# RG-LRU gate branch: turning the gate projection to channel-major by 16-bit-plane DMA transposes instead of TensorE transposes, with regrouped gate columns

A Trainium2 kernel in Tile, reviewed for correctness before it was run.

## The reference

~~~python
import jax, jax.numpy as jnp
from jax import lax
import numpy as np
D_MODEL = 1024
BATCH = 1
SEQ = 256
DEPTH = 2
N_A_LAYERS = DEPTH // 2
N_B_LAYERS = DEPTH - N_A_LAYERS
D_FF = 2816
D_RNN = 1344
N_LRU_BLOCKS = 16
LRU_BLOCK = D_RNN // N_LRU_BLOCKS
CONV_WIDTH = 4
LRU_C = 8.0
N_HEADS = 16
HEAD_DIM = 64
D_ATTN = N_HEADS * HEAD_DIM
Q_BLOCK = 128
EPS = 1e-6
kernel_name = "yoco_rglru_forgetting_attention_macaron"
def rms_norm(x, g):
    xf = x.astype(jnp.float32)
    y = xf * lax.rsqrt(jnp.mean(xf * xf, axis=-1, keepdims=True) + EPS)
    return (y * g.astype(jnp.float32)).astype(x.dtype)
def swiglu(x, w_gate, w_up, w_down):
    return (jax.nn.silu(x @ w_gate) * (x @ w_up)) @ w_down
def causal_depthwise_conv(x, w, b):
    S = x.shape[1]
    xp = jnp.pad(x, ((0, 0), (CONV_WIDTH - 1, 0), (0, 0)))
    y = b
    for k in range(CONV_WIDTH):
        y = y + xp[:, k:k + S] * w[k]
    return y
def rg_lru(x, w_a, b_a, w_x, b_x, lam):
    Bn, S, _ = x.shape
    xb = x.reshape(Bn, S, N_LRU_BLOCKS, LRU_BLOCK)
    r = jax.nn.sigmoid(jnp.einsum('bsnc,ncd->bsnd', xb, w_a).reshape(Bn, S, D_RNN) + b_a)
    i = jax.nn.sigmoid(jnp.einsum('bsnc,ncd->bsnd', xb, w_x).reshape(Bn, S, D_RNN) + b_x)
    log_a = -LRU_C * r.astype(jnp.float32) * jax.nn.softplus(-lam.astype(jnp.float32))
    a = jnp.exp(log_a)
    u = jnp.sqrt(-jnp.expm1(2.0 * log_a)) * (i * x).astype(jnp.float32)
    def combine(c1, c2):
        a1, b1 = c1
        a2, b2 = c2
        return a1 * a2, a2 * b1 + b2
    _, h = lax.associative_scan(combine, (a, u), axis=1)
    return h.astype(x.dtype)
def recurrent_block(x, w_in, conv_w, conv_b, w_a, b_a, w_x, b_x, lam, w_out):
    gx = x @ w_in
    gate, rec = gx[..., :D_RNN], gx[..., D_RNN:]
    rec = causal_depthwise_conv(rec, conv_w, conv_b)
    rec = rg_lru(rec, w_a, b_a, w_x, b_x, lam)
    return (jax.nn.gelu(gate) * rec) @ w_out
def shared_kv(h, g, w_kv, w_f, b_f):
    Bn, S, _ = h.shape
    hn = rms_norm(h, g)
    kv = (hn @ w_kv).reshape(Bn, S, 2, N_HEADS, HEAD_DIM)
    k = kv[:, :, 0].transpose(0, 2, 1, 3)
    v = kv[:, :, 1].transpose(0, 2, 1, 3)
    log_f = jax.nn.log_sigmoid((hn @ w_f + b_f).astype(jnp.float32))
    c = jnp.cumsum(log_f, axis=1).transpose(0, 2, 1)
    return k, v, c
def forgetting_attention(xq, w_q, w_o, k, v, c):
    Bn, S, _ = xq.shape
    q = (xq @ w_q).reshape(Bn, S, N_HEADS, HEAD_DIM).transpose(0, 2, 1, 3) * (HEAD_DIM ** -0.5)
    outs = []
    for blk in range(S // Q_BLOCK):
        q0 = blk * Q_BLOCK
        end = q0 + Q_BLOCK
        logits = jnp.einsum('bhqd,bhkd->bhqk', q[:, :, q0:end], k[:, :, :end]).astype(jnp.float32)
        logits = logits + c[:, :, q0:end, None] - c[:, :, None, :end]
        qpos = q0 + jnp.arange(Q_BLOCK)
        kpos = jnp.arange(end)
        logits = jnp.where(kpos[None, :] <= qpos[:, None], logits, -jnp.inf)
        p = jax.nn.softmax(logits, axis=-1).astype(v.dtype)
        outs.append(jnp.einsum('bhqk,bhkd->bhqd', p, v[:, :, :end]))
    o = jnp.concatenate(outs, axis=2).transpose(0, 2, 1, 3).reshape(Bn, S, D_ATTN)
    return o @ w_o
def setup_inputs(seed: int = 0) -> dict:
    key = jax.random.key(seed)
    ks = iter(jax.random.split(key, 40))
    f32 = jnp.float32
    def nrm(shape, fan_in):
        return jax.random.normal(next(ks), shape, f32) * (fan_in ** -0.5)
    def gain(shape):
        return 1.0 + 0.05 * jax.random.normal(next(ks), shape, f32)
    def small(shape):
        return 0.02 * jax.random.normal(next(ks), shape, f32)
    L, NA, NB = DEPTH, N_A_LAYERS, N_B_LAYERS
    x = jax.random.normal(next(ks), (BATCH, SEQ, D_MODEL), f32)
    u = jax.random.uniform(next(ks), (NA, D_RNN), f32, minval=0.9, maxval=0.999)
    a0 = u ** (1.0 / LRU_C)
    rg_lambda = jnp.log(a0) - jnp.log1p(-a0)
    return {
        "x": x,
        "ffn1_pre_g": gain((L, D_MODEL)),
        "ffn1_w_gate": nrm((L, D_MODEL, D_FF), D_MODEL),
        "ffn1_w_up": nrm((L, D_MODEL, D_FF), D_MODEL),
        "ffn1_w_down": nrm((L, D_FF, D_MODEL), D_FF),
        "ffn1_post_g": gain((L, D_MODEL)),
        "mix_pre_g": gain((L, D_MODEL)),
        "mix_post_g": gain((L, D_MODEL)),
        "ffn2_pre_g": gain((L, D_MODEL)),
        "ffn2_w_gate": nrm((L, D_MODEL, D_FF), D_MODEL),
        "ffn2_w_up": nrm((L, D_MODEL, D_FF), D_MODEL),
        "ffn2_w_down": nrm((L, D_FF, D_MODEL), D_FF),
        "ffn2_post_g": gain((L, D_MODEL)),
        "rg_w_in": nrm((NA, D_MODEL, 2 * D_RNN), D_MODEL),
        "rg_conv_w": nrm((NA, CONV_WIDTH, D_RNN), CONV_WIDTH),
        "rg_conv_b": small((NA, D_RNN)),
        "rg_w_a": nrm((NA, N_LRU_BLOCKS, LRU_BLOCK, LRU_BLOCK), LRU_BLOCK),
        "rg_b_a": small((NA, D_RNN)),
        "rg_w_x": nrm((NA, N_LRU_BLOCKS, LRU_BLOCK, LRU_BLOCK), LRU_BLOCK),
        "rg_b_x": small((NA, D_RNN)),
        "rg_lambda": rg_lambda,
        "rg_w_out": nrm((NA, D_RNN, D_MODEL), D_RNN),
        "kv_norm_g": gain((D_MODEL,)),
        "w_kv": nrm((D_MODEL, 2 * D_ATTN), D_MODEL),
        "w_fgate": nrm((D_MODEL, N_HEADS), D_MODEL),
        "b_fgate": jax.random.uniform(next(ks), (N_HEADS,), f32, minval=1.0, maxval=4.0),
        "attn_w_q": nrm((NB, D_MODEL, D_ATTN), D_MODEL),
        "attn_w_o": nrm((NB, D_ATTN, D_MODEL), D_ATTN),
    }
def reference(x, ffn1_pre_g, ffn1_w_gate, ffn1_w_up, ffn1_w_down, ffn1_post_g,
              mix_pre_g, mix_post_g,
              ffn2_pre_g, ffn2_w_gate, ffn2_w_up, ffn2_w_down, ffn2_post_g,
              rg_w_in, rg_conv_w, rg_conv_b, rg_w_a, rg_b_a, rg_w_x, rg_b_x, rg_lambda, rg_w_out,
              kv_norm_g, w_kv, w_fgate, b_fgate, attn_w_q, attn_w_o):
    h = x
    k = v = c = None
    for layer in range(DEPTH):
        if layer == N_A_LAYERS:
            k, v, c = shared_kv(h, kv_norm_g, w_kv, w_fgate, b_fgate)
        f = swiglu(rms_norm(h, ffn1_pre_g[layer]), ffn1_w_gate[layer], ffn1_w_up[layer], ffn1_w_down[layer])
        h = h + 0.5 * rms_norm(f, ffn1_post_g[layer])
        hn = rms_norm(h, mix_pre_g[layer])
        if layer < N_A_LAYERS:
            j = layer
            m = recurrent_block(hn, rg_w_in[j], rg_conv_w[j], rg_conv_b[j], rg_w_a[j], rg_b_a[j],
                                rg_w_x[j], rg_b_x[j], rg_lambda[j], rg_w_out[j])
        else:
            j = layer - N_A_LAYERS
            m = forgetting_attention(hn, attn_w_q[j], attn_w_o[j], k, v, c)
        h = h + rms_norm(m, mix_post_g[layer])
        f = swiglu(rms_norm(h, ffn2_pre_g[layer]), ffn2_w_gate[layer], ffn2_w_up[layer], ffn2_w_down[layer])
        h = h + 0.5 * rms_norm(f, ffn2_post_g[layer])
    return h
_drawn_inputs = setup_inputs
def setup_inputs(seed=0):
    import zlib
    import numpy as np
    out = dict(_drawn_inputs(seed))
    spreads = {}
    factors = {'rg_b_a': 8.0, 'rg_b_x': 8.0}
    for name, (base, spread) in spreads.items():
        noise = np.random.default_rng([zlib.crc32(name.encode()), seed]).standard_normal(out[name].shape)
        drawn = base * np.exp(spread * noise) if base else spread * noise
        out[name] = __import__('jax').numpy.asarray(drawn.astype(out[name].dtype))
    for name, factor in factors.items():
        out[name] = (out[name] * factor).astype(out[name].dtype)
    return out
~~~

## The kernel before

This version passed the check below.

Parts that the change does not touch are left out, as marked.

~~~python
import math
from contextlib import ExitStack
import concourse.bass as bass
import concourse.tile as tile
from concourse import mybir
from concourse.masks import make_identity
from concourse._compat import with_exitstack
F32 = mybir.dt.float32
F32R = mybir.dt.float32r
BF16 = mybir.dt.bfloat16
U16 = mybir.dt.uint16
AF = mybir.ActivationFunctionType
ALU = mybir.AluOpType
AX = mybir.AxisListType
P = 128
D = 1024
S = 256
DFF = 2816
DRNN = 1344
BLK = 84
RT = 126
NRT = 11
NH = 16
HD = 64
EPS = 1e-6
RAW = 5
WB = 9
LAG = 7
MID = 4
NEG = -1e30
LOAD = 1.9
LATE = 4.0
SHARE = 0.8
def width(i):
    return RT if i < 10 else BLK
@with_exitstack
def trunk_kernel(ctx: ExitStack, tc: tile.TileContext, A: dict, out: bass.AP):
# ... lines 38 to 40 left out
    cpool = ctx.enter_context(tc.tile_pool(name="const", bufs=1))
    wpool = ctx.enter_context(tc.tile_pool(name="w", bufs=1))
    hpool = ctx.enter_context(tc.tile_pool(name="h", bufs=1))
    spool = ctx.enter_context(tc.tile_pool(name="small", bufs=4))
    psum = ctx.enter_context(tc.tile_pool(name="psum", bufs=1, space=bass.MemoryType.PSUM))
    dram = ctx.enter_context(tc.tile_pool(name="dram", bufs=1, space=bass.MemoryType.DRAM))
# ... lines 47 to 50 left out
    def mmbank():
        return psum.tile([P, 512], F32, tag="mm", name=nm("mm"), bufs=4)
    def gtbank():
        return psum.tile([P, 512], F32, tag="gt", name=nm("gt"), bufs=2)
    def trbank():
        return psum.tile([P, 512], F32, tag="tr", name=nm("tr"), bufs=2)
# ... lines 57 to 61 left out
    purse = [0.0]
    def defer(n, fn):
        pend.append([n, fn])
    def tick():
# ... lines 66 to 73 left out
        while queue and purse[0] > 0:
            cost, _, fn = queue.pop(0)
            purse[0] -= cost
            fn()
    def flush(key):
        n = max([i for i, q in enumerate(queue) if q[1] == key], default=-1)
        with tc.high_priority():
            for _ in range(n + 1):
                queue.pop(0)[2]()
    h = [hpool.tile([P, D], F32, tag=f"h{t}", name=f"h{t}") for t in range(2)]
    def load_h(t, a, b, q=nc.sync):
        q.dma_start(h[t][:, a * P:b * P], A["x"][0, t * P:(t + 1) * P, a * P:b * P])
    grow0 = spool.tile([P, 512], F32, tag="junk", name="grow0", bufs=1)[:16, :P]
    nc.scalar.dma_start(grow0, A["ffn1_pre_g"].rearrange("l (k p) -> (l k) p", p=P))
    ident = cpool.tile([P, P], F32, name="ident")
    make_identity(nc, ident)
    identr = cpool.tile([P, P], F32R, name="identr")
    nc.vector.tensor_copy(identr, ident)
    mhalf = cpool.tile([P, 1], F32, name="mhalf")
    nc.gpsimd.memset(mhalf, -0.5)
    warm = cpool.tile([P, 1], F32, name="warm")
    nc.scalar.activation(warm, mhalf, AF.Silu)
    def keep_busy(n):
        ps = trbank()
        for _ in range(n):
            nc.tensor.matmul(ps, nc.const_aps.tensor(1.0, (P, P), BF16), nc.const_aps.tensor(1.0, (P, 512), BF16),
                             start=True, stop=True)
    gT = cpool.tile([P, 56], F32, name="gT")
    def gains_T(rows, n, c):
        tp = trbank()
        nc.tensor.transpose(tp[:, :n], rows, ident[:n, :n])
        nc.vector.tensor_scalar(gT[:, c:c + n], tp[:, :n], 32.0, None, ALU.mult)
    GI = {("ffn1", 0): 0, ("ffn1", 1): 8, ("mix", 0): 16, ("mix", 1): 24,
          ("ffn2", 0): 32, ("ffn2", 1): 40, "kv": 48}
    xhi = hpool.tile([P, 8, S], F32R, name="xhi")
    xlo = hpool.tile([P, 8, S], F32R, name="xlo")
    def main_x(t, k):
        return xhi[:, k, t * P:(t + 1) * P], xlo[:, k, t * P:(t + 1) * P]
    def main_dest(gi, t):
        return (gi, xhi[:, :, t * P:(t + 1) * P], xlo[:, :, t * P:(t + 1) * P])
    class Unit:
        pass
    def new_raw():
        return wpool.tile([P, 1024], F32, tag="raw", name=nm("raw"), bufs=RAW)
    def load_raw(src, parts, n, pieces=1):
        v = new_raw()[:parts, :n]
        if len(src.shape) == 3:
            a, m = src.shape[1] // pieces, n // pieces
            for c in range(pieces):
                nc.sync.dma_start(v[:, c * m:(c + 1) * m].rearrange("p (a b) -> p a b", a=a),
                                  src[:, c * a:(c + 1) * a, :])
        else:
            nc.sync.dma_start(v, src)
        return v
    def split(rawv, parts, n, pieces=1, pin=False):
        u = Unit()
        hi = wpool.tile([P, 1024], F32R, tag="whi", name=nm("whi"), bufs=WB)
        lo = wpool.tile([P, 1024], F32R, tag="wlo", name=nm("wlo"), bufs=WB)
        m = n // pieces
        for c in range(0, n, m):
            up = nc.scalar.activation(hi[:parts, c:c + m], rawv[:, c:c + m], AF.Copy)
            if settled[0] or pin:
                tc.keep_in_program_order(up)
                settled[0] = False
            nc.vector.tensor_tensor(lo[:parts, c:c + m], rawv[:, c:c + m], hi[:parts, c:c + m].bitcast(F32), ALU.subtract)
        u.hi, u.lo = hi[:parts, :n], lo[:parts, :n]
        return u
    def mm3(ps, xh, xl, wh, wl, first, last):
        tensor_work(3 * wh.shape[1])
        nc.tensor.matmul(ps, xh, wh, start=first, stop=False)
        nc.tensor.matmul(ps, xh, wl, start=False, stop=False)
        nc.tensor.matmul(ps, xl, wh, start=False, stop=last)
    def mm3w(ps, wh, wl, xh, xl, first, last):
        tensor_work(3 * xh.shape[1])
        nc.tensor.matmul(ps, wh, xh, start=first, stop=False)
        nc.tensor.matmul(ps, wh, xl, start=False, stop=False)
        nc.tensor.matmul(ps, wl, xh, start=False, stop=last)
    def rstd_of(ss, n, f=1.0, add=nc.gpsimd):
        v = spool.tile([P, 1], F32, tag="nv", name=nm("nv"))
        add.tensor_scalar(v, ss[:, 0:1], ss[:, 1:2] if n == 2 else 0.0, D * EPS * f * f, ALU.add, ALU.add)
        r = spool.tile([P, 1], F32, tag="rstd", name=nm("rstd"), bufs=8)
        nc.gpsimd.tensor_tensor(r, v, mhalf, ALU.pow)
        return r
    def square_sum(src, acc, f=1.0):
        junk = spool.tile([P, D], BF16, tag="junk", name=nm("junk"), bufs=1)
        nc.scalar.activation(junk[:, :src.shape[1]], src, AF.Square, scale=f, accum_out=acc)
    def new_ss():
        return spool.tile([P, 2], F32, tag="ss", name=nm("ss"))
    def to_tp(src, n):
        tp = gtbank()
        for j in range(4):
            nc.tensor.transpose(tp[:, j * P:(j + 1) * P], src[:, n * 512 + j * P:n * 512 + (j + 1) * P], ident)
        return tp
    def x_upper(tp, dest, n):
        gi, xh, xl = dest
        xg = hpool.tile([P, 4, P], F32, tag="t1", name=nm("xg"), bufs=2)
        g = gT[:, gi + 4 * n:gi + 4 * n + 4].unsqueeze(2).to_broadcast([P, 4, P])
        nc.vector.tensor_tensor(xg, tp.rearrange("p (a b) -> p a b", a=4), g, ALU.mult)
        nc.scalar.activation(xh[:, 4 * n:4 * n + 4, :], xg, AF.Copy)
        return xg
    def x_lower(xg, dest, n):
        gi, xh, xl = dest
        nc.vector.tensor_tensor(xl[:, 4 * n:4 * n + 4, :], xg, xh[:, 4 * n:4 * n + 4, :].bitcast(F32), ALU.subtract)
    def to_x(tps, dest):
        with tc.high_priority():
            xg = [x_upper(tps[n], dest, n) for n in range(2)]
            for n in range(2):
                x_lower(xg[n], dest, n)
    def to_x_tiles(tps, dest):
        gi, xh, xl = dest
        def operands(k):
            return tps[k // 4][:, k % 4 * P:(k % 4 + 1) * P], gT[:, gi + k:gi + k + 1]
        with tc.high_priority():
            for k in range(8):
                src, g = operands(k)
                nc.scalar.activation(xh[:, k, :], src, AF.Copy, scale=g)
            for k in range(8):
                src, g = operands(k)
                nc.vector.scalar_tensor_tensor(xl[:, k, :], src, g, xh[:, k, :].bitcast(F32), ALU.mult, ALU.subtract)
    rs = [None, None]
    settled = [False]
# ... lines 195 to 198 left out
    def enter(t, dests, pf, gb, half, last=False, normed=False, wait=3):
        f = 1.0 / 16 if half else 1.0 / 32
        ss = new_ss()
        t1 = []
        urgent = tc.high_priority()
        urgent.__enter__()
        for n in range(2):
            square_sum(pf[n], ss[:, n:n + 1], f)
        for n in range(2):
            if n == 1 and last:
                r = rstd_of(ss, 2, f, nc.vector)
            t1.append(hpool.tile([P, 512], F32, tag="t1", name=nm("t1"), bufs=2))
            nc.vector.tensor_tensor(t1[n], pf[n], gb[:, n * 512:(n + 1) * 512], ALU.mult)
        if not last:
            r = rstd_of(ss, 2, f)
        sp, aq = nc.sync, nc.scalar
        pieces = [(n * 512, 512, None) for n in range(2)]
        if last:
            pieces = ([(0, 1024, sp)] if t == 0 else
                      [(0, 256, sp), (256, 256, aq), (512, 256, sp), (768, 256, aq)])
        for c, m, q in pieces:
            hn = h[t][:, c:c + m]
            for a in range(c, c + m, 512):
                n = min(m, 512)
                nc.vector.scalar_tensor_tensor(h[t][:, a:a + n], t1[a // 512][:, a % 512:a % 512 + n], r[:, 0:1],
                                               h[t][:, a:a + n], ALU.mult, ALU.add)
            if last:
# ... lines 226 to 229 left out
        def inputs():
            tps = [to_tp(h[t], n) for n in range(2)]
            for dest in dests:
                to_x(tps, dest)
            stat(t)
        def norm():
            with tc.high_priority():
                normed_x()
        def normed_x():
# ... lines 239 to 243 left out
            for n in range(2):
                hn.append(hpool.tile([P, 512], F32, tag="t1", name=nm("hn"), bufs=2))
# ... lines 246 to 258 left out
        else:
            defer(wait, inputs)
    def gain_bcast(src):
        gb = hpool.tile([P, D], F32, tag="gb", name=nm("gb"), bufs=1)
# ... lines 263 to 268 left out
    OPEN = 4
# ... lines 270 to 298 left out
    def run(n, lag_in=LAG, lag_out=LAG):
        s = state["a"]
        while state["b"] < n:
# ... lines 302 to 308 left out
            else:
                slot(1, b)
                state["b"] += 1
    def proj_items(w, c0, nn, get_x, post, nk=8):
        kper = min(1024 // nn, 4)
        acc = {}
        for k0 in range(0, nk, kper):
            kn = min(kper, nk - k0)
            def fetch(k0=k0, kn=kn, pieces=1):
                return load_raw(w[k0 * P:(k0 + kn) * P, c0:c0 + nn].rearrange("(k p) n -> p k n", p=P), P, kn * nn, pieces)
            def prep(fetch=fetch, kn=kn):
                return split(fetch(), P, kn * nn)
            def work(t, u, k0=k0, kn=kn, i=len(items)):
                if i < OPEN:
                    if k0 + kn == nk:
# ... lines 324 to 340 left out
            items.append((prep, work))
    def pair_items(wa, wb, c0, nn, get_x, post):
        acc = {}
        for k0 in range(0, 8, 2):
# ... lines 345 to 391 left out
    def ffn_items(pool_of, wg, wu, wd, post_g, next_dests, last=False, normed=False):
# ... lines 393 to 395 left out
        def hid_tiles(t):
            if t not in hid:
                hid[t] = (pool_of().tile([P, 22, P], F32R, tag=f"hhi{t}", name=nm("hhi"), bufs=1),
                          pool_of().tile([P, 22, P], F32R, tag=f"hlo{t}", name=nm("hlo"), bufs=1))
            return hid[t]
        def post_gate(c0, nn):
            def f(t, ps):
                s = pool_of().tile([P, 512], F32, tag="sil", name=nm("sil"), bufs=2)
# ... lines 404 to 406 left out
        def post_up(c0, nn):
            def f(t, ps):
                hh, hl = hid_tiles(t)
                s = sil[t][:, :nn]
                pr = pool_of().tile([P, 512], F32, tag="prod", name=nm("prod"), bufs=2)
                nc.vector.scalar_tensor_tensor(pr[:, :nn], ps, rs[t][:, 0:1], s, ALU.mult, ALU.mult)
                halves = hpool.tile([P, 512], F32, tag="t1", name=nm("pl"), bufs=2).bitcast(U16)[:, :2 * nn]
# ... lines 414 to 416 left out
                defer(2, lambda: hidden_T(halves, turned, hh, hl))
            def hidden_T(halves, turned, hh, hl):
                m, k0 = nn // P, c0 // P
                keep = tc.keep_in_program_order
                keep(nc.sync.dma_start(turned, halves, transpose=True))
                hv = hh[:, k0:k0 + m, :].rearrange("p a b -> p (a b)")
                lv = hl[:, k0:k0 + m, :].rearrange("p a b -> p (a b)")
                def join():
                    nc.gpsimd.tensor_copy(halves.rearrange("p (f h) -> p h f", h=2),
                                          turned.rearrange("p (h a) b -> p h (a b)", h=2))
# ... lines 427 to 430 left out
                defer(3, join)
                defer(7, parts)
            return f
        i0 = len(items)
        for i in range(5):
            proj_items(wg, i * 512, 512, main_x, post_gate(i * 512, 512))
            proj_items(wu, i * 512, 512, main_x, post_up(i * 512, 512))
        last_up = post_up(2560, 256)
        def post_both(t, pg, pu):
            post_gate(2560, 256)(t, pg)
            last_up(t, pu)
        pair_items(wg, wu, 2560, 256, main_x, post_both)
        def load_gb():
            box["gb"] = gain_bcast(post_g)
        ahead(i0 + 24, load_gb)
        def post_down(t, accs):
            enter(t, next_dests(t), accs, box["gb"], True, last, normed)
        row_items(wd, [P] * 22, lambda t, k: (hid[t][0][:, k, :], hid[t][1][:, k, :]), post_down, 4 if last else 2)
        return i0
    def std_dests(gi):
        return lambda t: [main_dest(gi, t)]
    pools = {}
    def open_pool(key, name):
        cm = tc.tile_pool(name=name, bufs=1, reuse_waits="tile")
        pools[key] = cm.__enter__()
        return cm
    def other_gains():
        grow = spool.tile([P, 512], F32, tag="junk", name="grow", bufs=1)[:40, :P]
        for i, name in enumerate(("mix_pre_g", "ffn2_pre_g")):
            nc.gpsimd.dma_start(grow[16 * i:16 * i + 16, :], A[name].rearrange("l (k p) -> (l k) p", p=P))
        nc.gpsimd.dma_start(grow[32:40, :], A["kv_norm_g"].rearrange("(k p) -> k p", p=P))
        defer(5, lambda: gains_T(grow, 40, 16))
    def log1p_into(dst, e, pool, shape, tag):
        d = pool.tile(shape, F32, name=nm(tag))
        s = pool.tile(shape, F32, name=nm(tag))
        q = pool.tile(shape, F32, name=nm(tag))
        w = pool.tile(shape, F32, name=nm(tag))
# ... lines 468 to 474 left out
        nc.vector.scalar_tensor_tensor(w, w, 1.0, s, ALU.add, ALU.mult)
        nc.vector.tensor_scalar(dst, w, 2.0, None, ALU.mult)
    rw_cm = tc.tile_pool(name="rgw", bufs=1)
    rw = rw_cm.__enter__()
    NP = 8 * NRT
    prow = rw.tile([NP, RT], F32, name="prow")
    par = rw.tile([RT, NP], F32, name="par")
    hb = rw.tile([RT, 2 * NRT], F32, name="hb")
    la = rw.tile([RT, NRT], F32, name="la")
    ex = rw.tile([RT, NRT], F32, name="ex")
    sp = rw.tile([RT, NRT], F32, name="sp")
    sp2 = rw.tile([RT, NRT], F32, name="sp2")
    sp4 = rw.tile([RT, NRT], F32, name="sp4")
    def rg_params_load():
        nc.gpsimd.memset(prow, 0.0)
        rows = [A["rg_conv_w"][0, i] for i in range(4)] + [A[n][0] for n in ("rg_conv_b", "rg_b_a", "rg_b_x", "rg_lambda")]
        for i, r in enumerate(rows):
            nc.gpsimd.dma_start(prow[i * NRT:i * NRT + 10, :], r[:10 * RT].rearrange("(t p) -> t p", p=RT))
            nc.gpsimd.dma_start(prow[i * NRT + 10:i * NRT + 11, :BLK], r[10 * RT:].rearrange("(t p) -> t p", p=BLK))
    def rg_params():
        tp = trbank()
        nc.tensor.transpose(tp[:RT, :NP], prow, ident[:NP, :NP])
        nc.vector.tensor_copy(par, tp[:RT, :NP])
        nc.vector.tensor_scalar(hb, par[:, 5 * NRT:7 * NRT], 0.5, None, ALU.mult)
        lam = par[:, 7 * NRT:8 * NRT]
        nc.scalar.activation(la, lam, AF.Abs)
        nc.scalar.activation(ex, la, AF.Exp, scale=-1.0)
        def rest():
            log1p_into(sp, ex, rw, [RT, NRT], "lp")
            nc.vector.tensor_scalar(la, lam, -1.0, 0.0, ALU.mult, ALU.max)
            nc.vector.tensor_tensor(sp, sp, la, ALU.add)
            nc.vector.tensor_scalar(sp2, sp, 2.0, None, ALU.mult)
            nc.vector.tensor_scalar(sp4, sp, -4.0, None, ALU.mult)
        defer(1, rest)
    gw = {}
    fcm = open_pool("f", "ffn_a")
    ffn_items(lambda: pools["f"], A["ffn1_w_gate"][0], A["ffn1_w_up"][0], A["ffn1_w_down"][0], A["ffn1_post_g"][0],
              std_dests(GI[("mix", 0)]), normed=True)
    n_ffn1 = len(items)
    GCOLS = [(0, 512), (512, 512), (1024, DRNN - 1024)]
    rg = {}
    def w_in(c0, n, k0, kn):
        return A["rg_w_in"][0, k0 * P:(k0 + kn) * P, c0:c0 + n].rearrange("(k p) n -> p k n", p=P)
    gacc = {}
    toks = {}
    plain = []
    xcs, tt, th, yy = {}, {}, {}, {}
    def add_gate_unit(g, k0, kn):
        c0, nn = GCOLS[g]
        def prep():
            return split(load_raw(w_in(c0, nn, k0, kn), P, kn * nn), P, kn * nn)
        def work(t, u):
            if k0 == 0:
                gacc[(g, t)] = mmbank()
            ps = gacc[(g, t)][:, :nn]
            for j in range(kn):
                k = k0 + j
                mm3(ps, *main_x(t, k), u.hi[:, j * nn:(j + 1) * nn], u.lo[:, j * nn:(j + 1) * nn], k == 0, k == 7)
            if k0 + kn == 8:
                if t not in toks:
                    toks[t] = pools["r"].tile([P, DRNN], F32, name=f"tok{t}")
                tok = toks[t][:, c0:c0 + nn]
                if (g, t) == (0, 0):
                    nc.scalar.activation(tok, ps, AF.Gelu_apprx_tanh)
                else:
                    nc.scalar.activation(tok, ps, AF.Copy)
                    plain.append(tok)
        rg[f"g{sum(n[0] == 'g' and n[1] != 'w' for n in rg)}"] = len(items)
        items.append((prep, work))
    def tiles_of(p):
        return [2 * p, 2 * p + 1] if p < 5 else [10]
    def pw(p):
        return RT if p < 5 else BLK
    def add_rec_units(p):
        tl = tiles_of(p)
        n = sum(width(i) for i in tl)
        c0 = DRNN + tl[0] * RT
        ks = [(0, 4), (4, 4)] if p < 5 else [(0, 8)]
        got = []
        for (k0, kn) in ks:
            def prep(k0=k0, kn=kn):
                return split(load_raw(w_in(c0, n, k0, kn), P, kn * n), P, kn * n)
            def work(t, u, k0=k0, kn=kn):
                got.append(u)
                if k0 + kn < 8:
                    return
                ps = mmbank()
                for j, i in enumerate(tl):
                    w = width(i)
                    for k in range(8):
                        uu, kk = got[k // kn], k % kn
                        o = kk * n + j * RT
                        mm3w(ps[:w, j * S:(j + 1) * S], uu.hi[:, o:o + w], uu.lo[:, o:o + w], xhi[:, k, :], xlo[:, k, :],
                             k == 0, k == 7)
                        if k == 3 or k == 7 and j == 0:
                            tick()
                conv(p, ps)
            rg[f"r{p}{'ab'[k0 // 4]}"] = len(items)
            items.append((prep, work))
    def conv(p, ps):
        tl, w = tiles_of(p), pw(p)
        if p >= 4:
            flush(("y", (p - 4) // 2))
        xc = pools["r"].tile([RT, 2, S], F32, tag="xc", name=nm("xc"), bufs=4)
# ... lines 579 to 582 left out
        def taps(j, i):
            for k in (2, 1, 0):
                s = 3 - k
                nc.vector.scalar_tensor_tensor(xc[:w, j, s:], ps[:w, j * S:(j + 1) * S - s],
                                               par[:w, k * NRT + i:k * NRT + i + 1], xc[:w, j, s:], ALU.mult, ALU.add)
        first = [(1.25, ("c", p), lambda j=j, i=i: taps(j, i)) for j, i in enumerate(tl)]
        n = max([i for i, q in enumerate(queue) if q[1][0] == "c"], default=-1)
        queue[n + 1:n + 1] = first
    def gw_unit(p):
        tl, w = tiles_of(p), pw(p)
        m = len(tl)
        n = m * RT if m == 2 else BLK
        box = {}
        def prep():
            v = box["w"] = rw.tile([P, 1024], F32, tag="gy", name=nm("gw"), bufs=6)[:w, :2 * m * n]
            nc.gpsimd.memset(v, 0.0)
            for g, name in enumerate(("rg_w_a", "rg_w_x")):
                src = A[name][0]
                o = g * m * n
                if m == 1:
                    nc.sync.dma_start(v[:, o:o + BLK], src[15])
                    continue
                nc.sync.dma_start(v[0:84, o:o + 84], src[3 * p])
                nc.sync.dma_start(v[84:126, o + 84:o + 168], src[3 * p + 1, 0:42, :])
                nc.sync.dma_start(v[0:42, o + n + 84:o + n + 168], src[3 * p + 1, 42:84, :])
                nc.sync.dma_start(v[42:126, o + n + 168:o + n + 252], src[3 * p + 2])
        def work():
            wv, xc = box["w"], xcs[p]
# ... lines 611 to 614 left out
            def gate(g, j, k, rows, start, stop):
                o = g * m * n + k * n + j * RT
                nc.tensor.matmul(ps[j][:w, g * S:(g + 1) * S], wv[rows, o:o + w], xc[rows, k, :], start=start, stop=stop,
                                 skip_group_check=True)
            for g in range(2):
                for j in range(m):
                    gate(g, j, j, slice(0, w), g == 0, m == 1)
            tick()
            if m == 2:
                for g in range(2):
                    gate(g, 0, 1, slice(0, 64), False, True)
                    gate(g, 1, 0, slice(64, w), False, True)
            th[p] = [pools["r"].tile([RT, 2, S], F32, tag=f"th{g}", name=nm("th"), bufs=3) for g in range(2)]
            for g in range(2):
# ... lines 629 to 635 left out
    def after_gates(p):
        tl, w = tiles_of(p), pw(p)
        m = len(tl)
        z, b, xc = th[p][0][:w, :m, :], th[p][1][:w, :m, :], xcs[p][:w, :m, :]
        box = {}
        def zz():
            if p % 2 == 0:
                tt[p // 2] = pools["r"].tile([RT, 4, S], F32, tag="tt", name=nm("tt"), bufs=3)
            t_ = box["t"] = tt[p // 2][:, 2 * (p % 2):2 * (p % 2) + 2, :]
            for (dst, f, c) in ((t_, AF.Tanh, sp2), (th[p][0], AF.Exp, sp4)):
                for j, i in enumerate(tl):
                    nc.scalar.activation(dst[:w, j, :], th[p][0][:w, j, :], f, bias=c[:w, i:i + 1], scale=c[:w, i:i + 1])
            nc.vector.scalar_tensor_tensor(xc, b, 1.0, xc, ALU.add, ALU.mult)
        def newton():
            nc.vector.tensor_scalar(z, z, 0.5, 0.5, ALU.mult, ALU.add)
            nc.vector.scalar_tensor_tensor(b, box["t"][:w, :m, :], 1.0, z, ALU.add, ALU.mult)
        def newton2():
            nc.vector.scalar_tensor_tensor(b, b, 2.0, z, ALU.subtract, ALU.mult)
            nc.vector.tensor_scalar(z, b, -2.0, -1.0, ALU.mult, ALU.add)
        s = m / 2
        queue.extend([(0.7 * s, ("n", p), zz), (1.0 * s, ("n", p), newton), (1.0 * s, ("n", p), newton2)])
        if p % 2 == 1:
            batch(p // 2)
    def batch(g):
        pairs = [p for p in (2 * g, 2 * g + 1)]
        tps, ys = {}, {}
        def roots():
            for (a, b, w) in parts_of(g):
                v = tt[g][:w, a:b, :]
                nc.scalar.activation(v, v, AF.Sqrt)
            while plain:
                v = plain.pop(0)
                tc.keep_in_program_order(nc.scalar.activation(v, v, AF.Gelu_apprx_tanh))
        def u_of(p):
            w, m = pw(p), len(tiles_of(p))
            v = tt[g][:w, 2 * (p % 2):2 * (p % 2) + m, :]
            nc.vector.scalar_tensor_tensor(v, th[p][1][:w, :m, :], -1.0, v, ALU.mult, ALU.mult)
            nc.vector.tensor_tensor(v, v, xcs[p][:w, :m, :], ALU.mult)
        def scan(p, j):
            w = pw(p)
            v = tt[g][:w, 2 * (p % 2) + j, :]
            nc.vector.tensor_tensor_scan(v, th[p][0][:w, j, :], v, 0.0, ALU.mult, ALU.add)
        def gate_T(t):
            tok = toks[t][:, 4 * g * RT:]
            tp = tps[t] = trbank()
            for j in range(len(pairs) * 2 if g < 2 else 3):
                w = width(4 * g + j)
                nc.tensor.transpose(tp[:w, j * P:(j + 1) * P], tok[:, j * RT:j * RT + w], ident)
        def product(t):
            y = ys[t] = pools["r"].tile([RT, 4, P], F32, tag="y", name=nm("y"), bufs=2)
            if t == 0:
                yy[g] = [rw.tile([P, 1024], F32R, tag="gy", name=nm("y"), bufs=6).rearrange("p (t a b) -> p t a b", t=2, a=4)
                         for _ in range(2)]
            for (a, b, w) in parts_of(g):
                tp = tps[t][:w, a * P:b * P].rearrange("p (a b) -> p a b", a=b - a)
                nc.vector.tensor_tensor(y[:w, a:b, :], tp, tt[g][:w, a:b, t * P:(t + 1) * P], ALU.mult)
                nc.scalar.activation(yy[g][0][:w, t, a:b, :], y[:w, a:b, :], AF.Copy)
        def low(t):
            yh, yl = yy[g]
            for (a, b, w) in parts_of(g):
                nc.vector.tensor_tensor(yl[:w, t, a:b, :], ys[t][:w, a:b, :], yh[:w, t, a:b, :].bitcast(F32), ALU.subtract)
        key = ("y", g)
        q = [(0.0, key, roots)]
        for p in pairs:
            s = len(tiles_of(p)) / 2
            q.append((1.3 * s, key, lambda p=p: u_of(p)))
            q += [(0.72, key, lambda p=p, j=j: scan(p, j)) for j in range(len(tiles_of(p)))]
        q.append((0.0, key, lambda: (gate_T(0), gate_T(1))))
        for t in range(2):
            q.append((0.7, key, lambda t=t: product(t)))
        for t in range(2):
            q.append((0.7, key, lambda t=t: low(t)))
        queue.extend(q)
    def parts_of(g):
        return [(0, 4, RT)] if g < 2 else [(0, 2, RT), (2, 3, BLK)]
    for g in range(2):
        for k0 in range(0, 8, 2):
            add_gate_unit(g, k0, 2)
    for p in range(4):
        add_rec_units(p)
    for k0 in (0, 3, 6):
        add_gate_unit(2, k0, min(3, 8 - k0))
    add_rec_units(4)
    add_rec_units(5)
    for p in range(6):
        gw_unit(p)
    n_rg = len(items)
    RG_ORDER = ("0g0 0g1 0g2 0g3 0g4 0g5 0g6 0g7 1g0 1g1 r0 1g2 r1 gw0 1g3 1g4 r2 gw1 1g5 1g6 r3 gw2 1g7 "
                "0g8 0g9 0g10 r4 gw3 r5 1g8 gw4 1g9 1g10 gw5").split()
    OUT_ORDER = [0] * 8 + [1] * 6 + [0] * 3 + [1] * 5
    gbox = {}
    def load_gb(key, src):
        def f():
            gbox[key] = gain_bcast(src)
        return f
    def get_yy(t, k):
        flush(("y", k // 4))
        w = width(k)
        return [v[:w, t, k % 4, :] for v in yy[k // 4]]
    row_items(A["rg_w_out"][0], [width(i) for i in range(NRT)], get_yy,
              lambda t, accs: enter(t, [main_dest(GI[("ffn2", 0)], t)], accs, gbox["mix0"], False))
    ahead(n_rg, load_gb("mix0", A["mix_post_g"][0]))
    n_wout = len(items)
    kv = {}
    zx = [None, None]
    def dests_l1(t):
        if t == 0:
            for i, s in enumerate(("hhi0", "hlo0")):
                z = pools["f"].tile([P, 22, P], F32R, tag=s, name=nm("z" + s[1:3]), bufs=1)
                zx[i] = z[:, :16, :].rearrange("p (k t) b -> p k t b", t=2)
        return [main_dest(GI[("ffn1", 1)], t), (GI["kv"], zx[0][:, :, t, :], zx[1][:, :, t, :])]
    ffn_items(lambda: pools["f"], A["ffn2_w_gate"][0], A["ffn2_w_up"][0], A["ffn2_w_down"][0], A["ffn2_post_g"][0], dests_l1)
    n_ffn2 = len(items)
    def kv_tiles():
        lp = ctx.enter_context(tc.tile_pool(name="kv", bufs=1, reuse_waits="tile"))
        kv["kT"] = lp.tile([P, NH // 2, S], F32, name="kT")
        kv["v"] = [lp.tile([P, D], F32, name=f"v{t}") for t in range(2)]
        kv["lf"] = [lp.tile([P, NH + 8], F32, name=f"lf{t}")[:, :NH] for t in range(2)]
        kv["cq"] = [lp.tile([P, NH], F32, name=f"cq{t}") for t in range(2)]
        kv["bfb"] = lp.tile([P, NH], F32, name="bfb")
        kv["triu"] = lp.tile([P, P], F32, name="triu")
        kv["one"] = lp.tile([P, 32], F32, name="one")[:, :1]
        kv["bias0"] = lp.tile([P, NH, P], F32, name="bias0")
        kv["rows"] = dram.tile([NH, S], F32, name="crows")
        kv["roots"] = dram.tile([1, S], F32, name="roots")
        kv["bias1"] = dram.tile([P, NH, S], F32, name="bias1d")
    def kv_constants():
        keep = tc.keep_in_program_order
        triu = kv["triu"]
        keep(nc.gpsimd.dma_start(kv["bfb"], A["b_fgate"].partition_broadcast(P)))
        keep(nc.gpsimd.memset(triu, 1.0))
        keep(nc.gpsimd.affine_select(out=triu, in_=triu, compare_op=ALU.is_ge, fill=0.0, base=0,
                                     pattern=[[1, P]], channel_multiplier=-1))
        keep(nc.gpsimd.memset(kv["one"], 1.0))
    def only_earlier(v):
        tc.keep_in_program_order(
            nc.gpsimd.affine_select(out=v, in_=v, compare_op=ALU.is_ge, fill=NEG, base=0,
                                    pattern=[[0, 4], [-1, P]], channel_multiplier=1))
    def key_rows(v, h0, nh, k):
        tc.keep_in_program_order(nc.gpsimd.dma_start(v, kv["rows"][h0:h0 + nh, k * P:(k + 1) * P].partition_broadcast(P)))
    parts_of_bias = {}
    def bias_rows(i):
        def f():
            v = parts_of_bias[i] = pools["f"].tile([P, 512], F32, tag="sil", name=nm("bp"), bufs=2).rearrange(
# ... lines 780 to 782 left out
    def bias_part(i):
        def f():
            v = parts_of_bias.pop(i)
            only_earlier(v)
            tc.keep_in_program_order(nc.gpsimd.dma_start(kv["bias1"][:, 4 * i:4 * i + 4, P:], v))
# ... lines 788 to 791 left out
    def heads_T(ps, t, n, scale, dst):
        tok = pools["a"].tile([P, 512], F32, tag="pT", name=nm("htok"), bufs=4)
# ... lines 794 to 802 left out
    def root_rows():
# ... lines 804 to 806 left out
        kv["rb"] = pools["f"].tile([P, 512], F32, tag="prod", name="rb", bufs=2)[:, :S]
# ... lines 808 to 836 left out
    def post_f(t, ps):
        fp = pools["f"]
        z = fp.tile([P, NH], F32, tag="z", name=nm("z"), bufs=2)
        az = fp.tile([P, NH], F32, tag="az", name=nm("az"), bufs=2)
        lp = fp.tile([P, NH], F32, tag="lp", name=nm("lp"), bufs=2)
# ... lines 842 to 851 left out
    def running(t):
# ... lines 853 to 860 left out
        ct = pools["f"].tile([NH, P], F32, name=f"c{t}")
# ... lines 862 to 871 left out
    VCOLS = [(0, 344), (344, 340), (684, 340)]
    def v_items(c0, n, extra):
        nn = n + extra
        acc = {}
# ... lines 876 to 912 left out
    def att_tiles():
        ap = pools["a"]
        att["q"] = [ap.tile([P, NH // 2, P], F32, name=f"qT{t}") for t in range(2)]
        att["bias1"] = ap.tile([P, NH, S], F32, name="bias1")
        att["oh"] = [ap.tile([P, 8, P], F32R, name=f"oh{t}") for t in range(2)]
        att["ol"] = [ap.tile([P, 8, P], F32R, name=f"ol{t}") for t in range(2)]
    def attention(t):
# ... lines 920 to 925 left out
        G = NH // per
        def logits(hg):
# ... lines 928 to 938 left out
            if h0 % 8 == 0:
                box["sm"] = spool.tile([P, 8], F32, tag="sm", name=nm("sm"))
            for g in (hg, hg + 1):
                hds = range(g * per, (g + 1) * per)
                mx = spool.tile([P, 8], F32, tag="mx", name=nm("mx"))
                pe = ap.tile([P, per, w], F32, tag="pe", name=nm("pe"), bufs=3)
# ... lines 945 to 959 left out
        def turn(hg):
# ... lines 961 to 964 left out
            pT = box["pT", hg] = ap.tile([P, 4, P], F32, tag="pT", name=nm("pT"), bufs=4)
# ... lines 966 to 989 left out
    row_items(A["attn_w_o"][0], [P] * 8, lambda t, k: (att["oh"][t][:, k, :], att["ol"][t][:, k, :]),
              lambda t, accs: enter(t, [main_dest(GI[("ffn2", 1)], t)], accs, gbox["mix1"], False, wait=4),
              rows0=1, late=True)
    ahead(n_q[0] + 2, load_gb("mix1", A["mix_post_g"][1]))
# ... lines 994 to 996 left out
    ATT_ORDER = ("0 0 0 0 0 0 0 l0 0 1 n0 l0 1 1 t0 n0 1 l0 v0 1 t0 n0 l0 1 v0 n0 1 t0 l1 1 v0 t0 n1 l1 0 v0 "
# ... lines 998 to 1004 left out
    raws = [new_raw() for _ in range(OPEN)]
    def load_w(i, a, b, q=nc.sync):
        q.dma_start(raws[i][:, a * 512:b * 512].rearrange("p (k n) -> p k n", k=b - a),
                          A["ffn1_w_gate"][0, (2 * i + a) * P:(2 * i + b) * P, :512].rearrange("(k p) n -> p k n", p=P))
# ... lines 1009 to 1021 left out
    parts = [[wpool.tile([P, 1024], F32R, tag=s, name=nm(s), bufs=WB) for s in ("whi", "wlo")] for _ in range(OPEN)]
# ... lines 1023 to 1176 left out
_INS = ['x', 'ffn1_pre_g', 'ffn1_w_gate', 'ffn1_w_up', 'ffn1_w_down', 'ffn1_post_g', 'mix_pre_g', 'mix_post_g',
# ... lines 1178 to 1180 left out
_OUTS = [((1, 256, 1024), 'float32')]
def kernel(**inputs):
# ... lines 1183 to 1189 left out
    for name in _INS:
        a = _np.ascontiguousarray(inputs[name])
        arrays[f"in_{name}_dram"] = a
        args[name] = nc.dram_tensor(f"in_{name}_dram", a.shape, _mybir.dt.from_np(a.dtype), kind="ExternalInput").ap()
    outs = []
    for i, (shape, dtype) in enumerate(_OUTS):
        dt = _mybir.dt.from_np(_np.dtype(dtype))
        outs.append(nc.dram_tensor(f"out_{i}_dram", shape, dt, kind="ExternalOutput").ap())
# ... lines 1198 to 1203 left out
~~~

## The change

The gate half of the recurrent block is needed channel-major so that it can multiply the scanned state. The change takes this turn off TensorE and PSUM. Each fp32 gate block is split into two 16-bit planes, the planes are transposed by DMA, and GpSimd joins them again into `tokT`. Gate columns are regrouped as 504, 504 and 336 so that each group holds whole channel tiles, and GELU then runs on the turned tiles next to the other activations of its batch.

~~~diff
--- before.py
+++ after.py
@@ -158,8 +158,14 @@
         junk = spool.tile([P, D], BF16, tag="junk", name=nm("junk"), bufs=1)
         nc.scalar.activation(junk[:, :src.shape[1]], src, AF.Square, scale=f, accum_out=acc)
     def new_ss():
         return spool.tile([P, 2], F32, tag="ss", name=nm("ss"))
+    def planes(dst, src):
+        nc.gpsimd.tensor_copy(dst.rearrange("p (h f) -> p h f", h=2), src.bitcast(U16).rearrange("p (f h) -> p h f", h=2))
+    def swap(turned, halves):
+        tc.keep_in_program_order(nc.sync.dma_start(turned.rearrange("p (a b) -> p a b", b=P), halves, transpose=True))
+    def join(dst, turned):
+        nc.gpsimd.tensor_copy(dst, turned.rearrange("p (h f) -> p h f", h=2))
     def to_tp(src, n):
         tp = gtbank()
         for j in range(4):
             nc.tensor.transpose(tp[:, j * P:(j + 1) * P], src[:, n * 512 + j * P:n * 512 + (j + 1) * P], ident)
@@ -510,38 +516,61 @@
     fcm = open_pool("f", "ffn_a")
     ffn_items(lambda: pools["f"], A["ffn1_w_gate"][0], A["ffn1_w_up"][0], A["ffn1_w_down"][0], A["ffn1_post_g"][0],
               std_dests(GI[("mix", 0)]), normed=True)
     n_ffn1 = len(items)
-    GCOLS = [(0, 512), (512, 512), (1024, DRNN - 1024)]
+    GCOLS = [(0, 504), (504, 504), (1008, DRNN - 1008)]
     rg = {}
     def w_in(c0, n, k0, kn):
         return A["rg_w_in"][0, k0 * P:(k0 + kn) * P, c0:c0 + n].rearrange("(k p) n -> p k n", p=P)
     gacc = {}
-    toks = {}
-    plain = []
+    tokT = {}
     xcs, tt, th, yy = {}, {}, {}, {}
     def add_gate_unit(g, k0, kn):
         c0, nn = GCOLS[g]
+        step = 1024 // kn // 64 * 64 if kn < 3 else nn
         def prep():
-            return split(load_raw(w_in(c0, nn, k0, kn), P, kn * nn), P, kn * nn)
+            raw = new_raw()
+            v = raw[:, :kn * step].rearrange("p (k n) -> p k n", k=kn)
+            nc.sync.dma_start(v[:, :, :nn], w_in(c0, nn, k0, kn))
+            return split3(raw, kn, step, nn)
         def work(t, u):
             if k0 == 0:
                 gacc[(g, t)] = mmbank()
             ps = gacc[(g, t)][:, :nn]
             for j in range(kn):
-                k = k0 + j
-                mm3(ps, *main_x(t, k), u.hi[:, j * nn:(j + 1) * nn], u.lo[:, j * nn:(j + 1) * nn], k == 0, k == 7)
+                k, o = k0 + j, j * step
+                mm3(ps, *main_x(t, k), u.hi[:, o:o + nn], u.lo[:, o:o + nn], k == 0, k == 7)
             if k0 + kn == 8:
-                if t not in toks:
-                    toks[t] = pools["r"].tile([P, DRNN], F32, name=f"tok{t}")
-                tok = toks[t][:, c0:c0 + nn]
-                if (g, t) == (0, 0):
-                    nc.scalar.activation(tok, ps, AF.Gelu_apprx_tanh)
-                else:
-                    nc.scalar.activation(tok, ps, AF.Copy)
-                    plain.append(tok)
+                tok = pools["r"].tile([P, 512], F32, tag="tok", name=nm("tok"), bufs=2)
+                nc.scalar.activation(tok[:, :nn], ps, AF.Copy)
+                defer(5 if (g, t) == (0, 0) else 0, lambda: gate_T(g, t, tok, nn))
         rg[f"g{sum(n[0] == 'g' and n[1] != 'w' for n in rg)}"] = len(items)
         items.append((prep, work))
+    def split3(raw, kn, step, nn):
+        if step == nn:
+            return split(raw[:, :kn * nn], P, kn * nn)
+        u = Unit()
+        hi = wpool.tile([P, 1024], F32R, tag="whi", name=nm("whi"), bufs=WB)
+        lo = wpool.tile([P, 1024], F32R, tag="wlo", name=nm("wlo"), bufs=WB)
+        v, hv, lv = (x[:, :kn * step].rearrange("p (k n) -> p k n", k=kn)[:, :, :nn] for x in (raw, hi, lo))
+        nc.scalar.activation(hv, v, AF.Copy)
+        nc.vector.tensor_tensor(lv, v, hv.bitcast(F32), ALU.subtract)
+        u.hi, u.lo = hi, lo
+        return u
+    def gate_T(g, t, tok, nn):
+        m = 4 if g < 2 else 3
+        halves = hpool.tile([P, 512], F32, tag="t1", name=nm("pl"), bufs=2).bitcast(U16)[:, :2 * m * P]
+        hv = halves.rearrange("p (h j f) -> p h j f", h=2, j=m)
+        src = tok[:, :nn].bitcast(U16)
+        n = nn // RT
+        nc.gpsimd.tensor_copy(hv[:, :, :n, :RT], src[:, :2 * n * RT].rearrange("p (j f h) -> p h j f", h=2, f=RT))
+        if n < m:
+            nc.gpsimd.tensor_copy(hv[:, :, n, :BLK], src[:, 2 * n * RT:].rearrange("p (f h) -> p h f", h=2))
+        turned = tok.bitcast(U16)[:, :2 * m * P]
+        out = tokT[g, t] = pools["r"].tile([P, 4, P], F32, tag="tokT", name=nm("tokT"), bufs=6)
+        defer(1, lambda: swap(turned, halves))
+        defer(5, lambda: join(out[:, :m, :].rearrange("p a b -> p (a b)").bitcast(U16).rearrange(
+            "p (f h) -> p h f", h=2), turned))
     def tiles_of(p):
         return [2 * p, 2 * p + 1] if p < 5 else [10]
     def pw(p):
         return RT if p < 5 else BLK
@@ -657,16 +686,13 @@
         if p % 2 == 1:
             batch(p // 2)
     def batch(g):
         pairs = [p for p in (2 * g, 2 * g + 1)]
-        tps, ys = {}, {}
+        ys = {}
         def roots():
             for (a, b, w) in parts_of(g):
                 v = tt[g][:w, a:b, :]
                 nc.scalar.activation(v, v, AF.Sqrt)
-            while plain:
-                v = plain.pop(0)
-                tc.keep_in_program_order(nc.scalar.activation(v, v, AF.Gelu_apprx_tanh))
         def u_of(p):
             w, m = pw(p), len(tiles_of(p))
             v = tt[g][:w, 2 * (p % 2):2 * (p % 2) + m, :]
             nc.vector.scalar_tensor_tensor(v, th[p][1][:w, :m, :], -1.0, v, ALU.mult, ALU.mult)
@@ -674,22 +700,20 @@
         def scan(p, j):
             w = pw(p)
             v = tt[g][:w, 2 * (p % 2) + j, :]
             nc.vector.tensor_tensor_scan(v, th[p][0][:w, j, :], v, 0.0, ALU.mult, ALU.add)
-        def gate_T(t):
-            tok = toks[t][:, 4 * g * RT:]
-            tp = tps[t] = trbank()
-            for j in range(len(pairs) * 2 if g < 2 else 3):
-                w = width(4 * g + j)
-                nc.tensor.transpose(tp[:w, j * P:(j + 1) * P], tok[:, j * RT:j * RT + w], ident)
+        def gelu():
+            for t in range(2):
+                for (a, b, w) in parts_of(g):
+                    v = tokT[g, t][:w, a:b, :]
+                    nc.scalar.activation(v, v, AF.Gelu_apprx_tanh)
         def product(t):
             y = ys[t] = pools["r"].tile([RT, 4, P], F32, tag="y", name=nm("y"), bufs=2)
             if t == 0:
                 yy[g] = [rw.tile([P, 1024], F32R, tag="gy", name=nm("y"), bufs=6).rearrange("p (t a b) -> p t a b", t=2, a=4)
                          for _ in range(2)]
             for (a, b, w) in parts_of(g):
-                tp = tps[t][:w, a * P:b * P].rearrange("p (a b) -> p a b", a=b - a)
-                nc.vector.tensor_tensor(y[:w, a:b, :], tp, tt[g][:w, a:b, t * P:(t + 1) * P], ALU.mult)
+                nc.vector.tensor_tensor(y[:w, a:b, :], tokT[g, t][:w, a:b, :], tt[g][:w, a:b, t * P:(t + 1) * P], ALU.mult)
                 nc.scalar.activation(yy[g][0][:w, t, a:b, :], y[:w, a:b, :], AF.Copy)
         def low(t):
             yh, yl = yy[g]
             for (a, b, w) in parts_of(g):
@@ -697,11 +721,12 @@
         key = ("y", g)
         q = [(0.0, key, roots)]
         for p in pairs:
             s = len(tiles_of(p)) / 2
+            if p % 2 == 1:
+                q.append((0.0, key, gelu))
             q.append((1.3 * s, key, lambda p=p: u_of(p)))
             q += [(0.72, key, lambda p=p, j=j: scan(p, j)) for j in range(len(tiles_of(p)))]
-        q.append((0.0, key, lambda: (gate_T(0), gate_T(1))))
         for t in range(2):
             q.append((0.7, key, lambda t=t: product(t)))
         for t in range(2):
             q.append((0.7, key, lambda t=t: low(t)))
~~~

## The check

The check is the build for the chip, then a run in the instruction-level simulator with its race detector on. The run must end, and the outputs must be finite and agree with the reference within bounds. The ways it can end:

A. it passes
B. a data race: two accesses to the same memory (SBUF, PSUM or DRAM) that nothing orders, a PSUM bank conflict among them
C. a semaphore race: a wait that different increments can meet, or an increment or clear that is not ordered with a wait and can change what the wait sees
D. deadlock or hang: instructions wait on each other for ever, whether the build finds the cycle, the simulator stops, or the run times out
E. NaN or inf turns up in an output or on the way
F. wrong values: finite, but they differ from the reference by more than the check allows
G. a read of memory that was never written or still holds another tile's data, or an access out of bounds
H. the build refuses the kernel: no space, an operand or instruction that the hardware rules do not allow, or a check of the builder such as low-precision accumulation
I. the chip stops the program with an error

## The review, before the run

**Least trusted: the source of the transposing DMA.** `halves` is a fresh tile of tag `t1`, viewed as U16 and cut to `2 * m * P` columns. It is laid out as `p (h j f)`, with 128 columns in each of the `2 * m` blocks.

The writes are narrower than the blocks.
- `hv[:, :, :n, :RT]` fills columns 0–125 of each full block. Columns 126 and 127 stay unwritten.
- For g = 0 and 1 this writes 2·4·126 = 1008 of 1024 U16 per partition.
- For g = 2, n = 336 // 126 = 2. The last block gets `:BLK`, so 2·(126+126+84) = 672 of 768 are written and its columns 84–127 are missing.
- No memset covers the rest. By contrast, `prow` and the `gw` weights are zeroed before their partial fills.

`swap` then issues `nc.sync.dma_start(..., halves, transpose=True)` over the whole of `halves`, gaps included. Tag `t1` has two slots. `enter` and the FFN's `halves` have already cycled through them, writing up to the full 2 KiB. The gap bytes therefore still belong to an earlier tile when the DMA reads them.

The gaps land on partitions 126–127 of `turned` (84–127 for the last tile). The consumers slice `[:w, a:b, :]`, so values would not suffer, but the read itself is illegal. The FFN's own use of this scheme takes widths of 512 and 256, whole multiples of 128, so it has no such gap. `split3` also avoids its 504-in-512 gap by slicing `[:, :, :nn]`.

**Join before use.** `gelu` reads `tokT`, which `join` writes five ticks after `gate_T`. For g = 0 and 1 there are several units between. For (2,1) only `gw5` follows `1g10`, so the order depends on queue costs. About 4 units of queued work precede `gelu`, which looks close to the join. This is the second doubt.

**`tok` reuse.** There are two slots and six tiles. The third tile, (0,1) at `1g3`, comes eleven units after (0,0) at `0g3`, plus the extra ticks inside `r0` and `r1`. The join of (0,0) is due about 10 ticks after its tile, so it is emitted in time. Overwriting `tok` with `turned` is an ordinary tracked write after read, since the plane copies are traced before the DMA.

**`tokT`.** Six slots serve exactly six (g, t) pairs. No reuse.

**t1 slots.** (0,0), deferred by 5, and (1,0) call `gate_T` at about the same time and take both slots. Each is freed by its own swap, so no cycle shows.

**Space.** The visible part of pool `r` becomes xc 8192 + tt 12288 + th 12288 + y 4096 + tok 4096 + tokT 12288 = 53248 bytes. The visible part of pool `f` is 4·11264 + 4096 + 4096 = 53248 as well. It fits if the omitted lines add little.

**Indices.** `src` as `(j f h)` to `h j f` gives 126-wide tiles. The turned layout is plane, tile, token, and the join restores adjacent 16-bit halves. `tokT[f, j, token]` matches `product`. GELU after a bit-exact transpose does not change the arithmetic.

**Weights.** For kn = 2, step is 512, so 1024 columns fit. For kn = 3, 3·336 = 1008 fits and takes the `split` path. For the last pair of g = 2, step is 512 with 336 used. Matmul offsets use `j * step` with `nn` columns, all written.

**Transpose streams.** These transposes and the FFN's both go through `nc.sync`. The Trainium skill's DMA page warns of corruption between different transposing streams; here there is one. The dtype is 2-byte and the destination is SBUF.

**PSUM.** The change only removes uses of `trbank`. Gate accumulation is still one group per bank.

Chances: A 0.15, B 0.01, C 0.01, D 0.04, E 0.02, F 0.03, G 0.67, H 0.06, I 0.01.
Forecast: G

## The result

The version read memory that it had not written, or went out of bounds.

~~~text
RuntimeError: Attempt to read data for sbuf tensor pl_361_1879 (id: 339) accessed memory that's potentially conflicting with
  - hn_347_1779 (line 251, id: 329)
~~~

## The repair

A later version passed the same check. Against the failing version:

~~~diff
--- before.py
+++ after.py
@@ -556,20 +556,22 @@
         nc.vector.tensor_tensor(lv, v, hv.bitcast(F32), ALU.subtract)
         u.hi, u.lo = hi, lo
         return u
     def gate_T(g, t, tok, nn):
         m = 4 if g < 2 else 3
         halves = hpool.tile([P, 512], F32, tag="t1", name=nm("pl"), bufs=2).bitcast(U16)[:, :2 * m * P]
         hv = halves.rearrange("p (h j f) -> p h j f", h=2, j=m)
         src = tok[:, :nn].bitcast(U16)
         n = nn // RT
+        nc.gpsimd.memset(hv[:, :, :n, RT:], 0)
         nc.gpsimd.tensor_copy(hv[:, :, :n, :RT], src[:, :2 * n * RT].rearrange("p (j f h) -> p h j f", h=2, f=RT))
         if n < m:
+            nc.gpsimd.memset(hv[:, :, n, BLK:], 0)
             nc.gpsimd.tensor_copy(hv[:, :, n, :BLK], src[:, 2 * n * RT:].rearrange("p (f h) -> p h f", h=2))
         turned = tok.bitcast(U16)[:, :2 * m * P]
         out = tokT[g, t] = pools["r"].tile([P, 4, P], F32, tag="tokT", name=nm("tokT"), bufs=6)
         defer(1, lambda: swap(turned, halves))
         defer(5, lambda: join(out[:, :m, :].rearrange("p a b -> p (a b)").bitcast(U16).rearrange(
             "p (f h) -> p h f", h=2), turned))
     def tiles_of(p):
         return [2 * p, 2 * p + 1] if p < 5 else [10]
     def pw(p):
~~~

## Why

The fault is in `gate_T`, where a tile is filled in part and then read in full. `halves` is a new tile of tag `t1`, cut to `[:, :2 * m * P]` and viewed as `p (h j f)`, so each of its `2 * m` blocks is 128 U16 columns wide. The two copies that fill it are narrower:

- `hv[:, :, :n, :RT]` writes 126 of 128 columns in each full block.
- `hv[:, :, n, :BLK]` writes 84 of 128 in the last block of group 2.

Groups 0 and 1 have nn = 504, so n = 504 // 126 = 4 = m. The copy writes 2·4·126 = 1008 of 1024 U16 per partition, which leaves 16 (32 bytes) unwritten. Group 2 has nn = 336, n = 2 and m = 3. It writes 2·(126+126+84) = 672 of 768 and leaves 96.

`swap(turned, halves)` then issues a DMA whose source is all of `halves`. That is the only read of the tile in `gate_T`.

Tag `t1` has `bufs=2`, so the slot had earlier owners. The tool names `hn_347_1779` at line 251. The `hn.append(hpool.tile([P, 512], F32, tag="t1", ...))` line is line 245 of the old file. The change adds six lines above it (`planes`, `swap`, `join`), which makes it 251. Of the `ffn_items` calls printed, only `ffn1` of layer 0 passes `normed=True`, and its `hn` tiles use the tag shortly before the gate branch. The gap bytes were never written for the new tile and still belonged to `hn`. The simulator refuses such a read.

The FFN also names its `halves` `pl`, but there the widths are 512 and 256, whole multiples of 128, and that code passed before the change.

The repair adds two memsets.

- `nc.gpsimd.memset(hv[:, :, :n, RT:], 0)` writes 2·n·2 elements. For groups 0 and 1 that is 16, so 1008 + 16 = 1024. For group 2 it is 8.
- `nc.gpsimd.memset(hv[:, :, n, BLK:], 0)` writes 2·44 = 88, so 672 + 8 + 88 = 768.

Every source column now has a writer, and Tile orders those writes before the DMA. This is a cure for the read: the DMA now moves defined bytes. It changes no result. The padding columns become partitions 126–127 (84–127 for the last tile), and `gelu` and `product` read `tokT` only as `tokT[g, t][:w, a:b, :]`. Nothing in the repair is unrelated to the fault. The change of gate columns, `split3`, the `tok` and `tokT` slots and the defer counts were left as they were, and the repaired version passed.

The message gives no group or token tile, so which of the six `gate_T` calls raised it is not settled. It does not name the reading instruction either. That it is the DMA follows from the code. Turning fewer columns instead of padding them is not run.

## On a chip

Probably no wrong result: the DMA would carry stale bytes of the earlier tile into partitions past `w`, which the `[:w, a:b, :]` slices in `gelu` and `product` never read, so here only the checker objects. This rests on the code; no chip run is shown.

## The review in hindsight

The review was right. The deciding step was to compare the extent written with the extent read: "this writes 2·4·126 = 1008 of 1024 U16 per partition", set against a swap "over the whole of `halves`, gaps included". It closed the matter by noting two `t1` slots with earlier owners and no memset, and by seeing why the FFN's use of the same scheme is safe at widths of 512 and 256. It also predicted that values would not suffer, which fits a repair that only fills padding.

One loose end was left. The second doubt, that `gelu` for (2,1) might be emitted before `join`, was given as "looks close" rather than counted. The repaired version passed with those defer counts unchanged, so the doubt did not come true. Lines that bear on the margin, among them most of `tick`, are left out.

## What to carry to other kernels

When a scheme that worked on full 128-wide blocks is reused for narrower ones, count the elements written against the elements the next instruction reads, per partition and per group. A transposing DMA that takes the whole padded tile reads the padding even if no later consumer does. On a rotating tag, bytes left unwritten may still belong to an earlier tile, or may never have been written at all, so fill the padding, or narrow the read where the transpose's size rules allow it.
